# A change to a kernel

A Trainium2 kernel in Tile for eight cores. Each change is traced through the code before it is run; then its result is given, and at the end why.

## The inputs

From the reference program:

~~~python
D_MODEL = 1024
BATCH = 1
SEQ = 1024
DEPTH = 2
N_META = 16
BLOCK_Q = 128
N_A_LAYERS = DEPTH // 2
N_B_LAYERS = DEPTH - N_A_LAYERS
SB_HEADS = 16
SB_HEAD_DIM = D_MODEL // SB_HEADS
DIFF_HEADS = 8
DIFF_QK_DIM = D_MODEL // DIFF_HEADS // 2
DIFF_V_DIM = 2 * DIFF_QK_DIM
ROPE_DIM = DIFF_QK_DIM // 4
ROPE_THETA = 500000.0
D_FF = 4 * D_MODEL
EPS = 1e-6
kernel_name = "yoco_stickbreak_diffattn_hybrid"
_drawn_inputs = setup_float32
def setup_float32(seed: int = 0) -> dict:
    key = jax.random.key(0)
    ks = jax.random.split(key, 20)
    nrm = jax.random.normal
    f32 = jnp.float32
    def w(k, shape, fan_in):
        return nrm(k, shape, f32) * fan_in ** -0.5
    def gain(k, shape):
        return 1.0 + 0.05 * nrm(k, shape, f32)
    return {
        "x": nrm(ks[0], (BATCH, SEQ, D_MODEL), f32),
        "meta_tokens": nrm(ks[1], (N_META, D_MODEL), f32),
        "a_norm_g": gain(ks[2], (N_A_LAYERS, D_MODEL)),
        "a_w_qkv": w(ks[3], (N_A_LAYERS, D_MODEL, 3 * D_MODEL), D_MODEL),
        "a_w_o": w(ks[4], (N_A_LAYERS, D_MODEL, D_MODEL), D_MODEL),
        "kv_norm_g": gain(ks[5], (D_MODEL,)),
        "kv_w": w(ks[6], (D_MODEL, DIFF_HEADS * (2 * DIFF_QK_DIM + DIFF_V_DIM)), D_MODEL),
        "kv_k_norm_g": gain(ks[7], (2, DIFF_QK_DIM)),
        "b_norm_g": gain(ks[8], (N_B_LAYERS, D_MODEL)),
        "b_w_q": w(ks[9], (N_B_LAYERS, D_MODEL, DIFF_HEADS * 2 * DIFF_QK_DIM), D_MODEL),
        "b_q_norm_g": gain(ks[10], (N_B_LAYERS, 2, DIFF_QK_DIM)),
        "b_lambda": 0.1 * nrm(ks[11], (N_B_LAYERS, 4, DIFF_QK_DIM), f32),
        "b_subln_g": gain(ks[12], (N_B_LAYERS, DIFF_V_DIM)),
        "b_w_o": w(ks[13], (N_B_LAYERS, DIFF_HEADS * DIFF_V_DIM, D_MODEL), DIFF_HEADS * DIFF_V_DIM),
        "mlp_norm_g": gain(ks[14], (DEPTH, D_MODEL)),
        "mlp_w_in": w(ks[15], (DEPTH, D_MODEL, D_FF), D_MODEL),
        "mlp_w_out": w(ks[16], (DEPTH, D_FF, D_MODEL), D_FF),
    }
def setup_float32(seed=0):
    import zlib
    import numpy as np
    out = dict(_drawn_inputs(seed))
    spreads = {}
    factors = {'kv_k_norm_g': 5.485, 'b_norm_g': 6.253, 'b_q_norm_g': 4.932, 'b_subln_g': 3.261}
    for name, (base, spread) in spreads.items():
        noise = np.random.default_rng([zlib.crc32(name.encode()), seed]).standard_normal(out[name].shape)
        drawn = base * np.exp(spread * noise) if base else spread * noise
        out[name] = __import__('jax').numpy.asarray(drawn.astype(out[name].dtype))
    for name, factor in factors.items():
        out[name] = (out[name] * factor).astype(out[name].dtype)
    return out
def setup_inputs():
    return {k: jnp.asarray(v).astype(jnp.bfloat16) for k, v in setup_float32(0).items()}
~~~

## The kernel

This version passes the check below.

~~~python
import math
from contextlib import ExitStack
import numpy as np
import ml_dtypes
import concourse.bass as bass
from concourse import mybir
D = 1024
NM = 16
LAM_INIT = 0.8 - 0.6 * math.exp(-0.3)
EPS = 1e-6
CORES = ("core_a", "core_b", "hbm")
GROUPS = [list(range(8))]
STARTS = [0, 272, 528, 784]
SIZES = [272, 256, 256, 256]
NEG = -1e30
def input_shard_spec():
    return {
        "a_w_o": (None, CORES, None),
        "b_w_o": (None, CORES, None),
        "mlp_w_in": (None, None, CORES),
        "mlp_w_out": (None, CORES, None),
        "b_w_q": (None, None, CORES),
    }
def _consts():
    i = np.arange(128)
    k, q = i[:, None], i[None, :]
    ident = (k == q).astype(np.float32)
    tri = -(k >= q).astype(np.float32)
    nones = -np.ones((128, 128), np.float32)
    rot = np.zeros((128, 128), np.float32)
    for s in (0, 64):
        for d in range(8):
            rot[s + d + 8, s + d] = -1.0
            rot[s + d, s + d + 8] = 1.0
    half = 8
    inv = np.power(np.float32(500000.0), -np.arange(0, 16, 2, dtype=np.float32) / np.float32(16)).astype(np.float32)
    ang = np.arange(1040, dtype=np.float32)[:, None] * inv[None, :]
    c, s_ = np.cos(ang).T, np.sin(ang).T
    cos = np.ones((128, 1040), np.float32)
    sin = np.zeros((128, 1040), np.float32)
    for s in (0, 64):
        for o in (0, half):
            cos[s + o : s + o + 8] = c
            sin[s + o : s + o + 8] = s_
    maskA = np.where(k >= q, NEG, 0.0)
    triM = np.zeros((128, 128), np.float32)
    nM = np.zeros((2, 128, 128), np.float32)
    maskM = np.zeros((128, 128), np.float32)
    for hh in range(2):
        m = slice(32 * hh, 32 * hh + 16)
        triM[m, m] = tri[:16, :16]
        nM[hh, :, m] = -1.0
        maskM[m, :16] = maskA[:16, :16]
    f16 = np.concatenate([ident, tri, nones, triM, nM[0], nM[1], rot, cos, sin], 1).astype(np.float16)
    maskB = np.where(q > k, NEG, 0.0)
    on1024 = np.full((128, 128), 1.0 / 1024)
    on128 = np.full((128, 128), 1.0 / 128)
    blk = ((k // 64) == (q // 64)) / 64.0
    b16 = np.concatenate([ident, maskA, maskM, maskB, on1024, on128, blk], 1).astype(ml_dtypes.bfloat16)
    return f16, b16
def kernel(tc, ins, outs):
    nc = tc.nc
    F32, F16, BF = mybir.dt.float32, mybir.dt.float16, mybir.dt.bfloat16
    ACT = mybir.ActivationFunctionType
    ALU = mybir.AluOpType
    AX = mybir.AxisListType
    out = outs[0]
    x = ins["x"]
    f16np, b16np = _consts()
    cf_d = nc.inline_tensor(f16np, name="cf16")
    cb_d = nc.inline_tensor(b16np, name="cb16")
    fin_d = [nc.dram_tensor("finbuf%d" % c, [256, D], BF) for c in range(4)]
    with ExitStack() as st:
        wp = st.enter_context(tc.sbuf_pool(name="wp", bufs=1))
        sp = st.enter_context(tc.sbuf_pool(name="sp", bufs=2))
        ps = st.enter_context(tc.psum_pool(name="ps", bufs=2))
        cur = ["x"]
        def T(pe, fn, act=0.0, dve=0.0, par=False, serial=False, sig=None, lat=0.0, deps=()):
            return dict(pe=pe, fn=fn, act=act, dve=dve, par=par, serial=serial, sig=sig, lat=lat, deps=list(deps))
        def bank(shape, dt, nm):
            return ps.tile(shape, dt, name=nm + "_" + cur[0], tag="mm", bufs=3)
        def mm_psum():
            return bank([128, 512], F32, "mm")
        nc.scalar.preload_act_table_set("natural_log_exp_and_others")
        cf = wp.tile([128, f16np.shape[1]], F16, name="cf")
        cb = wp.tile([128, b16np.shape[1]], BF, name="cb")
        NF = 7 * 128
        idf, tri, nones, triM, nM0, nM1, rot = (cf[:, 128 * j : 128 * j + 128] for j in range(7))
        cos, sin = cf[:, NF : NF + 1040], cf[:, NF + 1040 : NF + 2080]
        idb, maskA, maskM, maskB, on1024, on128, blk = (cb[:, 128 * j : 128 * j + 128] for j in range(7))
        scr = nc.dram_tensor("scr", [8, 16], F16)
        n_pace = [0]
        def pace(ap):
            nc.sync.dma_start(out=scr[n_pace[0] : n_pace[0] + 1, :], in_=ap)
            n_pace[0] += 1
        def gvec(ap, n, name):
            t = wp.tile([128, n], BF, name=name + "b")
            with nc.allow_non_contiguous_dma("gain"):
                nc.sync.dma_start(out=t[:], in_=ap)
            return t
        def load_w3(dst, j, ap):
            nc.sync.dma_start(out=dst[:, j], in_=ap.rearrange("(c p) f -> p c f", p=128))
        xr = wp.tile([128, D], BF, name="xr")
        mr = wp.tile([2, D], BF, name="mr")
        pid = nc.sync.partition_id()
        for c in range(4):
            nc.sync.dma_start(out=xr[32 * c : 32 * c + 32, :], in_=x[0, bass.ds(pid * 32 + 256 * c, 32), :])
        nc.sync.dma_start(out=mr[:], in_=ins["meta_tokens"][bass.ds(pid * 2, 2), :])
        nc.sync.dma_start(out=cf[:, 0:NF], in_=cf_d[:, 0:NF])
        wqkv = wp.tile([128, 3, 8, 128], BF, name="wqkv", tag="wqkv")
        ga = gvec(ins["a_norm_g"][0].rearrange("(c p) -> p c", p=128), 8, "ga")
        for j in range(3):
            load_w3(wqkv, j, ins["a_w_qkv"][0, :, bass.ds(pid * 128 + 1024 * j, 128)])
        nc.sync.dma_start(out=cb[:], in_=cb_d[:, :])
        wo, win, wout = [], [], []
        for l in range(2):
            wo.append(wp.tile([128, D], BF, name="wo%d" % l))
            win.append(wp.tile([128, 8, 512], BF, name="win%d" % l))
            wout.append(wp.tile([128, 4, D], BF, name="wout%d" % l))
        def load_win(l):
            for q in range(4):
                nc.sync.dma_start(
                    out=win[l][:, 2 * q : 2 * q + 2],
                    in_=ins["mlp_w_in"][l, 256 * q : 256 * q + 256].rearrange("(c p) f -> p c f", p=128),
                )
        def load_wout(l):
            for q in range(4):
                nc.sync.dma_start(out=wout[l][:, q], in_=ins["mlp_w_out"][l, 128 * q : 128 * q + 128, :])
        eps_t = wp.tile([128, 1], F32, name="eps_t")
        nc.vector.memset(eps_t[:], EPS)
        ln8_t = wp.tile([128, 1], F32, name="ln8_t")
        nc.vector.memset(ln8_t[:], -math.log(8.0))
        OFF = [0, 34, 66, 98]
        RS = [34, 32, 32, 32]
        hA = wp.tile([128, 8, 130], F32, name="hA")
        yTs = {}
        def hview(c, l):
            o = OFF[c] + (2 if c == 0 and l == 1 else 0)
            return hA[:, :, o : OFF[c] + RS[c]]
        def perm(ap, r=34):
            v = ap.rearrange("p (R r) -> p R r", r=r)
            return v[:, :, 0:2], v[:, :, 2:r]
        def stage0():
            cur[0] = "stage0"
            ss = sp.tile([128, 2], F32, name="ss", tag="ss", bufs=1)
            nc.vector.memset(ss[:], 1.0)
            junk = sp.tile([128, D], BF, name="junk", tag="junk", bufs=1)
            nc.scalar.activation(junk[:], xr[:], ACT.Square, accum_out=ss[:, 0:1])
            nc.vector.scalar_tensor_tensor(junk[0:2], mr[:], 1.0, mr[:], ALU.mult, ALU.mult, accum_out=ss[0:2, 1:2])
            lnv = sp.tile([128, 2], F32, name="lnv", tag="lnv", bufs=1)
            nc.scalar.activation(lnv[:], ss[:], ACT.Ln, bias=eps_t[:], scale=1.0 / D)
            rs = sp.tile([128, 2], F32, name="rs0", tag="rs0", bufs=1)
            nc.scalar.activation(rs[:], lnv[:], ACT.Exp, scale=-0.5)
            xn = sp.tile([128, D], F16, name="xn", tag="xn", bufs=1)
            nc.vector.tensor_scalar(xn[:], xr[:], rs[:, 0:1], None, ALU.mult)
            mn = sp.tile([2, D], F16, name="mn", tag="mn", bufs=1)
            nc.vector.tensor_scalar(mn[:], mr[:], rs[0:2, 1:2], None, ALU.mult)
            ptm = bank([128, 8, 2], F16, "ptm")
            pt = bank([128, 8, 128], F16, "pt")
            for d in range(8):
                nc.tensor.transpose(pt[:, d, :], xn[:, 128 * d : 128 * d + 128], idf)
            for d in range(8):
                nc.tensor.transpose(ptm[:, d, :], mn[:, 128 * d : 128 * d + 128], idf[:2, :2])
            ys = [sp.tile([128, 8, RS[c]], F16, name="y%d" % c, tag="y%d" % c, bufs=1) for c in range(4)]
            yt = [sp.tile([128, 8, 8, RS[c]], F16, name="yT%d" % c, tag="yT%d" % c, bufs=1) for c in range(4)]
            gab = ga[:].unsqueeze(2)
            for c in range(4):
                m = 2 if c == 0 else 0
                nc.vector.tensor_tensor(ys[c][:, :, m:], pt[:, :, 32 * c : 32 * c + 32], gab.broadcast_to([128, 8, 32]), ALU.mult)
                if c == 0:
                    nc.vector.tensor_tensor(ys[0][:, :, 0:2], ptm[:], gab.broadcast_to([128, 8, 2]), ALU.mult)
                with tc.collective(replica_groups=GROUPS, shared_outs=[yt[c][:]], sems=1, stream="c%d" % c) as cc:
                    (recv,) = cc.sems
                    inc = cc.remote_dma_broadcast_einops(yt[c][:], ys[c][:], remote_sem=recv, repeat="R p c r -> S p c R r")
                    cc.wait_inc(recv, inc, acquire=[yt[c][:]])
                yTs[c] = yt[c][:].rearrange("p c R r -> p c (R r)")
            pace(ys[3][0:1, 0, 0:16])
        def stage0b():
            cur[0] = "stage0b"
            pt = bank([128, 8, 128], BF, "pth")
            pm = bank([128, 8, 2], BF, "ptmh")
            for d in range(8):
                nc.tensor.transpose(pm[:, d, :], mr[:, 128 * d : 128 * d + 128], idb[:2, :2])
                nc.tensor.transpose(pt[:, d, :], xr[:, 128 * d : 128 * d + 128], idb)
            nc.vector.tensor_copy(hA[:, :, 0:2], pm[:])
            nc.vector.tensor_copy(hA[:, :, 2:130], pt[:])
        qT = wp.tile([128, 1040], F16, name="qT")
        kP = wp.tile([128, 2, 1040], F16, name="kP")
        vP = wp.tile([128, 9, 256], F16, name="vP")
        kM = wp.tile([128, 128], F16, name="kM")
        vM = wp.tile([128, 128], F16, name="vM")
        xM = wp.tile([128, 8, 48], F16, name="xM")
        nc.gpsimd.memset(kP[64:128, 0, :], 0.0)
        nc.gpsimd.memset(kP[0:64, 1, :], 0.0)
        nc.gpsimd.memset(vP[:], 0.0)
        nc.gpsimd.memset(kM[:], 0.0)
        nc.gpsimd.memset(vM[:], 0.0)
        nc.gpsimd.memset(xM[:], 0.0)
        KT = [(0, 16)] + [(16 + 128 * i, 128) for i in range(8)]
        CT = [[0, 1, 2], [3, 4], [5, 6], [7, 8]]
        def vcols(c, d, t):
            if c:
                o = KT[t][0] - STARTS[c]
                return yTs[c][:, d, o : o + 128]
            return yP[0][:, d, KT[t][0] : KT[t][0] + KT[t][1]]
        yP = [None]
        def in_order():
            yP[0] = sp.tile([128, 8, 272], F16, name="yP", tag="yP", bufs=1)
            v = yTs[0].rearrange("p c (R r) -> p c R r", r=34)
            nc.vector.tensor_copy(yP[0][:, :, 0:16].rearrange("p c (R r) -> p c R r", R=8), v[:, :, :, 0:2])
            nc.vector.tensor_copy(yP[0][:, :, 16:272].rearrange("p c (R r) -> p c R r", R=8), v[:, :, :, 2:34])
        def qkvA(c):
            P, n = STARTS[c], SIZES[c]
            L = []
            def proj(j):
                xT = yTs[c]
                p = mm_psum()
                for d in range(8):
                    nc.tensor.matmul(p[:, :n], wqkv[:, j, d], xT[:, d, :], start=d == 0, stop=d == 7)
                if c:
                    return [(P, n, p[:, :n])]
                m, xx = perm(p[:, :n])
                return [(0, 16, m), (16, 256, xx)]
            def dst(ap, src):
                return ap if c else ap.rearrange("p (R r) -> p R r", R=8)
            def fq():
                cur[0] = "qkvA_%d" % c
                for o, w, src in proj(0):
                    nc.vector.tensor_scalar(dst(qT[:, o : o + w], src), src, 0.125, None, ALU.mult)
            def fk():
                cur[0] = "qkvA_%d" % c
                for o, w, src in proj(1):
                    nc.vector.tensor_copy(dst(kP[0:64, 0, o : o + w], src), src[0:64])
                    nc.vector.tensor_copy(dst(kP[64:128, 1, o : o + w], src), src[64:128])
                if c == 0:
                    for hh in range(2):
                        nc.vector.tensor_copy(kM[:, 32 * hh : 32 * hh + 16], kP[:, hh, 0:16])
            def fv(t):
                def f():
                    cur[0] = "qkvA_%d" % c
                    pv = mm_psum()
                    if t == 0:
                        for hh in range(2):
                            nc.vector.tensor_copy(
                                xM[:, :, 32 * hh : 32 * hh + 16].rearrange("p c (R r) -> p c R r", r=2),
                                yTs[0].rearrange("p c (R r) -> p c R r", r=34)[:, :, :, 0:2],
                            )
                        for d in range(8):
                            nc.tensor.matmul(pv[:48, :128], xM[:, d, :], wqkv[:, 2, d], start=d == 0, stop=d == 7)
                        for hh in range(2):
                            nc.vector.tensor_copy(
                                vM[32 * hh : 32 * hh + 16, 64 * hh : 64 * hh + 64],
                                pv[32 * hh : 32 * hh + 16, 64 * hh : 64 * hh + 64],
                            )
                        return
                    for d in range(8):
                        nc.tensor.matmul(pv[:, :128], vcols(c, d, t), wqkv[:, 2, d], start=d == 0, stop=d == 7)
                    nc.vector.tensor_copy(
                        vP[:, t, :].rearrange("p (a b) -> p a b", b=64)[:, 0:4:3, :],
                        pv[:, :128].rearrange("p (a b) -> p a b", b=64),
                    )
                return f
            L.append(T(1.15, fq, dve=0.5))
            L.append(T(1.15, fk, dve=0.8))
            if c == 0:
                L.append(T(0, in_order, dve=0.7))
            for t in CT[c][::-1]:
                L.append(T(0.57, fv(t), dve=0.25))
            return L
        items = []
        for c in range(4):
            for t in range(CT[c][-1], -1, -1):
                items.append((c, t))
        st_ = {}
        oTs = {}
        acc_cur = {}
        def a1(i):
            c, t = items[i]
            cur[0] = "attnA_%d" % c
            P, n = STARTS[c], SIZES[c]
            kp, kn = KT[t]
            S = ps.tile([128, 512], F32, name="S_" + cur[0], tag="S", bufs=4)
            if t == 0:
                nc.tensor.matmul(S[:, :n], kM[:], qT[:, P : P + n], start=True, stop=True, skip_group_check=True)
                if c == 0:
                    nc.tensor.matmul(S[:, :16], idb, maskM[:, :16], start=False, stop=True, skip_group_check=True)
                v = dict(S=S, lo=0, w=n, S2=S[:, :n], dims=1)
            else:
                lo = max(kp - P, 0)
                w = n - lo
                for hh in range(2):
                    o = hh * w
                    nc.tensor.matmul(S[:, o : o + w], kP[:, hh, kp : kp + 128], qT[:, P + lo : P + n], start=hh == 0, stop=True, skip_group_check=True)
                    if kp >= P:
                        nc.tensor.matmul(S[:, o : o + 128], idb, maskA, start=False, stop=True, skip_group_check=True)
                v = dict(S=S, lo=lo, w=w, S2=S[:, : 2 * w], dims=2)
            st_[i] = v
            m = v["w"] * v["dims"]
            e = sp.tile([128, 512], F32, name="e", tag="e", bufs=4)
            v["e"], v["m"] = e, m
        def a_exp(i):
            v = st_[i]
            nc.scalar.activation(v["e"][:, : v["m"]], v["S2"], ACT.Exp)
            nc.vector.tensor_scalar(v["e"][:, : v["m"]], v["e"][:, : v["m"]], 2.0**60, None, ALU.min)
        def a_ln(i):
            v = st_[i]
            m = v["m"]
            nc.scalar.activation(v["e"][:, :m], v["e"][:, :m], ACT.Ln, bias=1.0)
            s = sp.tile([128, 512], F16, name="spt", tag="spt", bufs=4)
            nc.vector.tensor_tensor(s[:, :m], v["S2"], v["e"][:, :m], ALU.max)
            v["sp"] = s
        def a3(i):
            c, t = items[i]
            cur[0] = "attnA_%d" % c
            v = st_[i]
            S, w, lo, s = v["S"], v["w"], v["lo"], v["sp"]
            n = SIZES[c]
            a, alo = acc_cur.get(c, (None, None))
            if t == 0:
                nc.tensor.matmul(S[:, :n], triM, s[:, :n], start=False, stop=True, skip_group_check=True)
                aw = n - alo
                for hh in range(2):
                    nc.tensor.matmul(S[:, alo:n], (nM0, nM1)[hh], a[:, hh * aw : hh * aw + aw], start=False, stop=True, skip_group_check=True)
            else:
                nc.tensor.matmul(S[:, : 2 * w], tri, s[:, : 2 * w], start=False, stop=True, skip_group_check=True)
                if a is not None:
                    aw = n - alo
                    S3 = S[:, : 2 * w].rearrange("p (h w) -> p h w", h=2)
                    nc.tensor.matmul(
                        S3[:, :, alo - lo : w], nones, a[:, : 2 * aw].rearrange("p (h w) -> p h w", h=2),
                        start=False, stop=True, skip_group_check=True,
                    )
                    na = sp.tile([128, 512], F16, name="na", tag="na", bufs=3)
                    na3 = na[:, : 2 * w].rearrange("p (h w) -> p h w", h=2)
                    s3 = s[:, : 2 * w].rearrange("p (h w) -> p h w", h=2)
                    if alo > lo:
                        nc.gpsimd.tensor_copy(na3[:, :, : alo - lo], s3[:, :, : alo - lo])
                    nc.vector.tensor_tensor(
                        na3[:, :, alo - lo :], a[:, : 2 * aw].rearrange("p (h w) -> p h w", h=2), s3[:, :, alo - lo :], ALU.add
                    )
                    acc_cur[c] = (na, lo)
                else:
                    acc_cur[c] = (s, lo)
            wT = sp.tile([128, 512], F16, name="wT", tag="wT", bufs=3)
            nc.scalar.activation(wT[:, : v["m"]], v["S2"], ACT.Exp)
            v["wT"] = wT
        def a4(i):
            c, t = items[i]
            cur[0] = "attnA_%d" % c
            v = st_.pop(i)
            n, w, lo = SIZES[c], v["w"], v["lo"]
            first = t == CT[c][-1]
            if first:
                v_o = ps.tile([128, 512], F32, name="o_" + cur[0], tag="acc", bufs=1)
                oTs["ps"] = v_o
            acc_o = oTs["ps"]
            if t == 0:
                nc.tensor.matmul(acc_o[:, :n], vM[:], v["wT"][:, :n], start=False, stop=True, skip_group_check=True)
                oT = sp.tile([128, 272], F16, name="oT", tag="oT", bufs=2)
                if c:
                    nc.vector.tensor_copy(oT[:, :n], acc_o[:, :n])
                else:
                    m, xx = perm(oT[:])
                    nc.vector.tensor_copy(m, acc_o[:, 0:16].rearrange("p (R r) -> p R r", R=8))
                    nc.vector.tensor_copy(xx, acc_o[:, 16:272].rearrange("p (R r) -> p R r", R=8))
                oTs[c] = oT
            else:
                for hh in range(2):
                    nc.tensor.matmul(
                        acc_o[:, lo:n], vP[:, t, 128 * hh : 128 * hh + 128], v["wT"][:, hh * w : hh * w + w],
                        start=first and hh == 0, stop=True, skip_group_check=True,
                    )
        NI = len(items)
        def a_iter(i):
            def fn():
                if 0 <= i + 3 < NI:
                    a1(i + 3)
                if 0 <= i + 2 < NI:
                    a_exp(i + 2)
                if 0 <= i + 1 < NI:
                    a_ln(i + 1)
                if 0 <= i < NI:
                    a3(i)
                if 0 <= i - 1 < NI:
                    a4(i - 1)
            def cols(k):
                if not 0 <= k < NI:
                    return 0
                c, t = items[k]
                return SIZES[c] * (1 if t == 0 else 2) - (2 * max(KT[t][0] - STARTS[c], 0) if t else 0)
            pe = (cols(i + 3) + 2 * cols(i) + cols(i - 1)) / 1950.0
            act = sum(cols(i + k) / 1200.0 + 0.07 for k in (0, 1, 2))
            k = min(max(i + 3, 0), NI - 1)
            sig = None
            if 0 <= i - 1 < NI and items[i - 1][1] == 0:
                sig = "oT0_%d" % items[i - 1][0]
            return T(pe, fn, act=act, dve=act * 0.9, par=True, deps=["qkvA%d" % items[k][0]], sig=sig, lat=0.3)
        evac_i = [0]
        def evac_rs(dst, src):
            evac_i[0] += 1
            if evac_i[0] % 2:
                nc.scalar.copy(dst, src)
            else:
                nc.vector.tensor_copy(dst, src)
        def rows(c, l):
            return 32 if l == 1 else RS[c]
        rd = {}
        rsrcs = {}
        def reduce_scatter(c, rsrc, r):
            rdst = sp.tile([128, 8 * r], F16, name="rdst%d" % c, tag="rdst%d" % c, bufs=1)
            with tc.collective(replica_groups=GROUPS, shared_outs=[rdst[:]], shared_ins=[rsrc[:]], sems=1, stream="c%d" % c) as cc:
                (recv,) = cc.sems
                inc = cc.remote_dma_broadcast_einops(
                    rdst[:], rsrc[:], remote_sem=recv, reduce="R p S f -> S p f", op=ALU.add
                )
                cc.wait_inc(recv, inc, acquire=[rdst[:]], acquire_for_writing=[rsrc[:]])
            return rdst
        def norm_gather(c, l, g, name):
            r = rows(c, l)
            def fn():
                cur[0] = "norm" + name
                rdst = rd.pop(c)
                h = hview(c, l)
                y = sp.tile([128, 8, r], F16, name="y%d" % c, tag="y%d" % c, bufs=1)
                yT = sp.tile([128, 8, 8, r], F16, name="yT%d" % c, tag="yT%d" % c, bufs=1)
                with tc.collective(replica_groups=GROUPS, shared_outs=[yT[:]], sems=1, stream="c%d" % c) as cc:
                    nc.vector.tensor_tensor(h, h, rdst[:].rearrange("p (c r) -> p c r", c=8), ALU.add)
                    sq = sp.tile([128, 8, 34], BF, name="sq", tag="sq")
                    nc.scalar.activation(sq[:, :, :r], h, ACT.Square)
                    if g is not None:
                        hg = sp.tile([128, 8, 34], F32, name="hg", tag="hg")
                        nc.vector.tensor_tensor(hg[:, :, :r], h, g().unsqueeze(2).broadcast_to([128, 8, r]), ALU.mult)
                    pm = mm_psum()
                    for d in range(8):
                        nc.tensor.matmul(pm[:, :r], on1024, sq[:, d, :r], start=d == 0, stop=d == 7)
                    lnv = sp.tile([128, 34], F32, name="lnr", tag="lnr")
                    nc.scalar.activation(lnv[:, :r], pm[:, :r], ACT.Ln, bias=eps_t[:])
                    rstd = sp.tile([128, 34], F32, name="rstd", tag="rstd")
                    nc.scalar.activation(rstd[:, :r], lnv[:, :r], ACT.Exp, scale=-0.5)
                    src = h if g is None else hg[:, :, :r]
                    nc.vector.tensor_tensor(y[:], src, rstd[:, :r].unsqueeze(1).broadcast_to([128, 8, r]), ALU.mult)
                    (recv,) = cc.sems
                    inc = cc.remote_dma_broadcast_einops(yT[:], y[:], remote_sem=recv, repeat="R p c r -> S p c R r")
                    cc.wait_inc(recv, inc, acquire=[yT[:]])
                yTs[c] = yT[:].rearrange("p c R r -> p c (R r)")
            return [T(0.5, fn, sig="y" + name, lat=4.5)]
        def out_tiles(c, l, name, cost, mm, extra=None):
            r = rows(c, l)
            n = 8 * r
            per = 2 if n <= 256 else 1
            L = []
            def f(g):
                def fn():
                    cur[0] = name
                    if g == 0:
                        rsrcs[c] = sp.tile([128, 8, 8 * r], F16, name="rsrc%d" % c, tag="rsrc%d" % c, bufs=1)
                    p = mm_psum()
                    for b in range(per):
                        mm(p[:, b * n : b * n + n], g * per + b)
                    dst = rsrcs[c][:].rearrange("p S (c r) -> p c S r", c=8)[:, g * per : g * per + per]
                    evac_rs(dst, p[:, : per * n].rearrange("p (c S r) -> p c S r", c=per, S=8))
                    if g == 8 // per - 1:
                        rd[c] = reduce_scatter(c, rsrcs[c], r)
                return fn
            for g in range(8 // per):
                L.append(T(cost * per, f(g), act=0.25 * per, dve=0.3 * per, sig="rs_" + name if g == 8 // per - 1 else None, lat=5.0))
            return L
        def proj_o(c, l):
            n = 8 * rows(c, l)
            def mm(p, d):
                nc.tensor.matmul(p, wo[l][:, 128 * d : 128 * d + 128], oTs[c][:, :n], start=True, stop=True)
            return out_tiles(c, l, "proj%d_%d" % (l, c), 0.135, mm)
        def mlp(c, l):
            n = 8 * rows(c, l)
            L = []
            hids = {}
            def fin(m):
                def fn():
                    cur[0] = "mlp%d_%d" % (l, c)
                    if m == 0:
                        hids[0] = sp.tile([128, 4, 272], F16, name="hid", tag="hid")
                    hid = hids[0]
                    p = mm_psum()
                    for d in range(8):
                        nc.tensor.matmul(p[:, :n], win[l][:, d, 128 * m : 128 * m + 128], yTs[c][:, d, :], start=d == 0, stop=d == 7)
                    rl = sp.tile([128, 272], F16, name="rl", tag="rl", bufs=3)
                    nc.scalar.activation(rl[:, :n], p[:, :n], ACT.Relu)
                    nc.vector.tensor_tensor(hid[:, m, :n], rl[:, :n], rl[:, :n], ALU.mult)
                return fn
            for m in range(4):
                L.append(T(1.1, fin(m), act=0.3, dve=0.2))
            def mm(p, d):
                for m in range(4):
                    nc.tensor.matmul(p, wout[l][:, m, 128 * d : 128 * d + 128], hids[0][:, m, :n], start=m == 0, stop=m == 3)
            return L + out_tiles(c, l, "mlp%d_%d" % (l, c), 0.54, mm)
        kB = wp.tile([128, 1040], F16, name="kB")
        vB = wp.tile([128, 9, 128], F16, name="vB")
        qB = wp.tile([128, 2, 1040], F16, name="qB")
        nc.gpsimd.memset(qB[64:128, 0, :], 0.0)
        nc.gpsimd.memset(qB[0:64, 1, :], 0.0)
        WB = {}
        def normrope(c, j):
            P, n = (16, 256) if c == 0 and j == 2 else (STARTS[c], SIZES[c])
            v = {}
            def f1():
                cur[0] = "qkvB_%d" % c
                g2 = gl["q2" if j == 2 else "k2"]
                p = mm_psum()
                for d in range(8):
                    rhs = yTs[c][:, d, :] if c or j == 0 else perm(yTs[c][:, d, :])[1]
                    nc.tensor.matmul(p[:, :n], WB["w"][:, j, d], rhs, start=d == 0, stop=d == 7)
                qg = sp.tile([128, 272], F16, name="qg", tag="qg")
                sq = sp.tile([128, 272], BF, name="sq2", tag="sq2")
                if c or j:
                    parts = [(qg[:, :n], sq[:, :n], p[:, :n])]
                else:
                    m, xx = perm(p[:, :n])
                    parts = [
                        tuple(a[:, lo:hi].rearrange("p (R r) -> p R r", R=8) for a in (qg, sq)) + (v_,)
                        for lo, hi, v_ in ((0, 16, m), (16, 272, xx))
                    ]
                for dq, ds_, src in parts:
                    nc.vector.tensor_scalar(dq, src, g2[:], None, ALU.mult)
                    nc.scalar.activation(ds_, src, ACT.Square)
                v["qg"], v["sq"] = qg, sq
            def f2():
                cur[0] = "qkvB_%d" % c
                qg, sq = v["qg"], v["sq"]
                pr = mm_psum()
                nc.tensor.matmul(pr[:, :n], rot, qg[:, :n], start=True, stop=True)
                pm = mm_psum()
                nc.tensor.matmul(pm[:, :n], blk, sq[:, :n], start=True, stop=True)
                lnv = sp.tile([128, 272], F32, name="lnq", tag="lnq")
                nc.scalar.activation(lnv[:, :n], pm[:, :n], ACT.Ln, bias=eps_t[:])
                if j == 2:
                    nc.scalar.activation(lnv[:, :n], lnv[:, :n], ACT.Exp, scale=-0.5, bias=ln8_t[:])
                else:
                    nc.scalar.activation(lnv[:, :n], lnv[:, :n], ACT.Exp, scale=-0.5)
                nc.vector.tensor_tensor(qg[:, :n], qg[:, :n], cos[:, P : P + n], ALU.mult)
                t2 = sp.tile([128, 272], F16, name="t2", tag="t2")
                nc.vector.tensor_tensor(t2[:, :n], pr[:, :n], sin[:, P : P + n], ALU.mult)
                t3 = sp.tile([128, 272], F32, name="t3", tag="t3", bufs=1)
                nc.vector.tensor_tensor(t3[:, :n], qg[:, :n], t2[:, :n], ALU.add)
                if j == 2:
                    for s in range(2):
                        h = slice(64 * s, 64 * s + 64)
                        nc.vector.tensor_tensor(qB[h, s, P : P + n], t3[h, :n], lnv[h, :n], ALU.mult)
                else:
                    nc.vector.tensor_tensor(kB[:, P : P + n], t3[:, :n], lnv[:, :n], ALU.mult)
            return T(1.1, f1, act=0.35, dve=0.35), T(0.3, f2, act=0.7, dve=1.0, serial=True)
        def qkvB(c):
            P = STARTS[c]
            k1, k2 = normrope(c, 0)
            q1, q2 = normrope(c, 2)
            def fv(t):
                def fn():
                    cur[0] = "qkvB_%d" % c
                    kp, kn = KT[t]
                    pv = mm_psum()
                    for d in range(8):
                        nc.tensor.matmul(pv[:kn, :128], vcols(c, d, t), WB["w"][:, 1, d], start=d == 0, stop=d == 7)
                    nc.vector.tensor_copy(vB[:kn, t, :], pv[:kn, :128])
                return T(0.57, fn, dve=0.2)
            vs = [fv(t) for t in CT[c]]
            return [k1, q1, k2] + ([T(0, in_order, dve=0.7)] if c == 0 else []) + vs[:1] + [q2] + vs[1:]
        nlam = wp.tile([128, 1], F32, name="nlam")
        gsl = wp.tile([128, 1], F32, name="gsl")
        def attnB(c):
            P, n = STARTS[c], SIZES[c]
            V = {0: {}, 1: {}}
            box = {}
            def b1(u):
                def fn():
                    cur[0] = "attnB_%d" % c
                    v = V[u]
                    t = 2 * c + u
                    qp = 16 + 128 * t
                    nk = 16 + 128 * (t + 1)
                    pieces = []
                    hi = nk
                    while hi > 0:
                        lo = max(0, hi - 512)
                        pieces.append((lo, hi))
                        hi = lo
                    Ssb = sp.tile([128, 2, 1040], F32, name="Ssb", tag="Ssb", bufs=2)
                    mx = sp.tile([128, 2, 4], F32, name="mx", tag="mx")
                    for ip, (lo, hi) in enumerate(pieces):
                        w = hi - lo
                        for s in range(2):
                            S = ps.tile([128, 512], F32, name="S_" + cur[0], tag="S", bufs=4)
                            nc.tensor.matmul(S[:, :w], qB[:, s, qp : qp + 128], kB[:, lo:hi], start=True, stop=True, skip_group_check=True)
                            if ip == 0:
                                nc.tensor.matmul(S[:, w - 128 : w], idb, maskB, start=False, stop=True, skip_group_check=True)
                            nc.vector.tensor_scalar(
                                Ssb[:, s, lo:hi], S[:, :w], 1.0, -3e38, ALU.mult, ALU.max, accum_out=mx[:, s, ip : ip + 1]
                            )
                    nm = sp.tile([128, 2], F32, name="nm", tag="nm")
                    nc.vector.tensor_reduce(nm[:], mx[:, :, : len(pieces)], axis=AX.X, op=ALU.max, negate=True)
                    pt = sp.tile([128, 2, 1040], F16, name="pt16", tag="pt16")
                    ds = sp.tile([128, 2], F32, name="ds", tag="ds")
                    for s in range(2):
                        nc.scalar.activation(pt[:, s, :nk], Ssb[:, s, :nk], ACT.Exp, bias=nm[:, s : s + 1], accum_out=ds[:, s : s + 1])
                    v.update(pt=pt, ds=ds, nk=nk, t=t)
                nk = 16 + 128 * (2 * c + u + 1)
                return T(2 * nk / 1950.0 + 0.1, fn, act=2 * nk / 1200.0 + 0.4, dve=2 * nk / 960.0 + 0.4)
            def b3(u):
                def fn():
                    cur[0] = "attnB_%d" % c
                    v = V[u]
                    pt, ds, nk = v["pt"], v["ds"], v["nk"]
                    rc = sp.tile([128, 2], F32, name="rc", tag="rc")
                    nc.vector.reciprocal(rc[:], ds[:])
                    nc.vector.tensor_tensor(rc[:, 1:2], rc[:, 1:2], nlam[:], ALU.mult)
                    for s in range(2):
                        nc.vector.tensor_scalar(pt[:, s, :nk], pt[:, s, :nk], rc[:, s : s + 1], None, ALU.mult)
                    wq = sp.tile([128, 1040], F16, name="wq", tag="wq")
                    nc.vector.tensor_tensor(wq[:, :nk], pt[:, 0, :nk], pt[:, 1, :nk], ALU.add)
                    v["wq"] = wq
                return T(0, fn, dve=(16 + 128 * (2 * c + u + 1)) / 960.0 + 0.4)
            def b4(u):
                def fn():
                    cur[0] = "attnB_%d" % c
                    v = V[u]
                    t, wq = v["t"], v["wq"]
                    wT = sp.tile([128, 9, 128], F16, name="wTB", tag="wTB")
                    ptr = bank([128, 8, 128], F16, "ptr")
                    for j in range(t + 1):
                        nc.tensor.transpose(ptr[:, j, :], wq[:, 16 + 128 * j : 144 + 128 * j], idf)
                    nc.scalar.copy(wT[:, 1 : t + 2, :], ptr[:, : t + 1, :])
                    ptm = bank([128, 8, 128], F16, "ptm")
                    nc.tensor.transpose(ptm[:16, 0, :], wq[:, 0:16], idf)
                    nc.vector.tensor_copy(wT[:16, 0, :], ptm[:16, 0, :])
                    v["wT"] = wT
                return T(0.07 * (2 * c + u + 2), fn, act=0.11 * (2 * c + u + 2), dve=0.1, serial=True)
            def b5(u):
                def fn():
                    cur[0] = "attnB_%d" % c
                    v = V[u]
                    t, wT = v["t"], v["wT"]
                    if u == 0:
                        box["acc"] = ps.tile([128, 512], F32, name="o_" + cur[0], tag="acc", bufs=1)
                    acc_o = box["acc"]
                    order = list(range(1, t + 2)) + [0]
                    for j in order:
                        kn = KT[j][1]
                        nc.tensor.matmul(
                            acc_o[:, 128 * u : 128 * u + 128], vB[:kn, j, :], wT[:kn, j, :],
                            start=j == 1, stop=j == 0, skip_group_check=True,
                        )
                return T(0.07 * (2 * c + u + 2), fn)
            def b6():
                cur[0] = "attnB_%d" % c
                acc_o = box["acc"]
                sq = sp.tile([128, 256], BF, name="sqo", tag="sqo")
                nc.scalar.activation(sq[:], acc_o[:, :256], ACT.Square)
                pm = mm_psum()
                nc.tensor.matmul(pm[:, :256], on128, sq[:], start=True, stop=True)
                lnv = sp.tile([128, 256], F32, name="lno", tag="lnq")
                nc.scalar.activation(lnv[:], pm[:, :256], ACT.Ln, bias=eps_t[:])
                nc.scalar.activation(lnv[:], lnv[:], ACT.Exp, scale=-0.5)
                oT = sp.tile([128, 272], F16, name="oT", tag="oT", bufs=2)
                nc.vector.scalar_tensor_tensor(oT[:, :256], acc_o[:, :256], gsl[:], lnv[:], ALU.mult, ALU.mult)
                oTs[c] = oT
            return [b1(0), b1(1), b3(0), b4(0), b3(1), b5(0), b4(1), b5(1), T(0.2, b6, act=0.9, dve=0.4, sig="oT1_%d" % c, lat=0.3)]
        def finish(c):
            def fn():
                cur[0] = "finish_%d" % c
                rdst = rd.pop(c)
                hb = sp.tile([128, 8, 32], BF, name="hb", tag="hb")
                fd = fin_d[c]
                with tc.collective(replica_groups=GROUPS, shared_outs=[fd[:, :]], sems=1, stream="c%d" % c) as cc:
                    nc.vector.tensor_tensor(hb[:], hview(c, 1), rdst[:].rearrange("p (c r) -> p c r", c=8), ALU.add)
                    pt = bank([128, 8, 128], BF, "ptf")
                    for d in range(8):
                        nc.tensor.transpose(pt[:32, d, :], hb[:, d, :], idb)
                    fin = sp.tile([32, D], BF, name="fin", tag="fin")
                    nc.vector.tensor_copy(fin[:], pt[:32].rearrange("p c f -> p (c f)"))
                    (recv,) = cc.sems
                    inc = cc.remote_dma_broadcast_einops(fd[:, :], fin[:], remote_sem=recv, repeat="R r f -> S (R r) f")
                    cc.wait_inc(recv, inc, acquire=[fd[:, :]])
                nc.sync.dma_start(out=out[0, 256 * c : 256 * c + 256, :], in_=fd[:, :])
            return [T(0.7, fn)]
        gm = [None, None]
        gl = {}
        def loads0():
            nc.sync.dma_start(out=wo[0][:], in_=ins["a_w_o"][0])
            gm[0] = gvec(ins["mlp_norm_g"][0].rearrange("(c p) -> p c", p=128), 8, "gm0")
            pace(kP[0:1, 0, 0:16])
            load_win(0)
            load_wout(0)
            nc.sync.dma_start(out=cf[:, NF:], in_=cf_d[:, NF:])
            gl["kv"] = gvec(ins["kv_norm_g"].rearrange("(c p) -> p c", p=128), 8, "gkv")
            gl["b"] = gvec(ins["b_norm_g"][0].rearrange("(c p) -> p c", p=128), 8, "gb")
            gl["k2"] = gvec(ins["kv_k_norm_g"].rearrange("s (d o) -> (s d) o", o=1), 1, "gk2")
            gl["q2"] = gvec(ins["b_q_norm_g"][0].rearrange("s (d o) -> (s d) o", o=1), 1, "gq2")
            gl["sub"] = gvec(ins["b_subln_g"][0].rearrange("(d o) -> d o", o=1), 1, "gsub")
            gm[1] = gvec(ins["mlp_norm_g"][1].rearrange("(c p) -> p c", p=128), 8, "gm1")
            gl["lam"] = wp.tile([128, 4, 64], BF, name="lamt")
            nc.sync.dma_start(out=gl["lam"][:], in_=ins["b_lambda"][0:1].broadcast_to([128, 4, 64]))
        def loads1():
            pace(oTs[1][0:1, 0:16])
            w = WB["w"] = wp.tile([128, 3, 8, 128], F16, name="wkv")
            load_w3(w.bitcast(BF) if 0 else w[:].bitcast(BF), 0, ins["kv_w"][:, bass.ds(pid * 128, 128)])
            load_w3(w[:].bitcast(BF), 1, ins["kv_w"][:, bass.ds(pid * 128 + 1024, 128)])
            load_w3(w[:].bitcast(BF), 2, ins["b_w_q"][0])
            nc.sync.dma_start(out=wo[1][:], in_=ins["b_w_o"][0])
        def fold(j):
            def fn():
                w, g = WB["w"], gl["b" if j == 2 else "kv"]
                nc.gpsimd.tensor_tensor(w[:, j], w[:, j].bitcast(BF), g[:].unsqueeze(2).broadcast_to([128, 8, 128]), ALU.mult)
            return T(0, fn, sig="wkv" if j == 2 else None)
        def loads2():
            pace(oTs[2][0:1, 0:16])
            load_win(1)
            load_wout(1)
        def lam():
            lpr = wp.tile([128, 2, 64], F32, name="lpr")
            l4 = gl["lam"][:].rearrange("p (a b) d -> p a b d", b=2)
            nc.vector.tensor_tensor(lpr[:], l4[:, :, 0, :], l4[:, :, 1, :], ALU.mult)
            lsm = wp.tile([128, 2], F32, name="lsm")
            nc.vector.tensor_reduce(lsm[:], lpr[:], axis=AX.X, op=ALU.add)
            lex = wp.tile([128, 2], F32, name="lex")
            nc.scalar.activation(lex[:], lsm[:], ACT.Exp)
            nc.vector.tensor_tensor(nlam[:], lex[:, 1:2], lex[:, 0:1], ALU.subtract)
            nc.vector.tensor_scalar(nlam[:], nlam[:], -LAM_INIT, None, ALU.add)
            nc.vector.tensor_scalar(gsl[:], gl["sub"][:], 1.0 - LAM_INIT, None, ALU.mult)
        streams = []
        def add(prio, L, deps=(), sig=None, lat=0.3):
            if sig is not None:
                L[-1]["sig"], L[-1]["lat"] = sig, lat
            streams.append(dict(prio=prio, L=L, i=0, ready=0.0, deps=list(deps)))
        stage0()
        for c in range(4):
            add(10 + c, qkvA(c), ["x%d" % c], sig="qkvA%d" % c)
        add(20, [a_iter(i) for i in range(-3, NI + 1)])
        add(5, [T(0.7, stage0b, dve=1.3, sig="h")], ["qkvA0"])
        add(0, [T(0, loads0, sig="l0")], ["qkvA0"])
        add(0, [T(0, loads1, sig="l1")], ["oT0_1"])
        add(0, [T(0, loads2, sig="l2")], ["oT0_2"])
        add(1, [fold(0), fold(1), fold(2)], ["l1"], lat=8)
        add(1, [T(0, lam, sig="lam")], ["oT0_3", "l0"])
        for c in range(4):
            k = "%d" % c
            add(30 + c, proj_o(c, 0), ["oT0_" + k, "l0"])
            add(29 + c / 10, norm_gather(c, 0, lambda: gm[0][:], "a" + k), ["rs_proj0_" + k, "h"])
            add(50 + c, mlp(c, 0), ["ya" + k])
            add(28 + c / 10, norm_gather(c, 0, None, "b" + k), ["rs_mlp0_" + k])
            add(60 + c, qkvB(c), ["yb" + k, "wkv"], sig="qkvB" + k)
            add(70 + c, attnB(c), ["qkvB%d" % j for j in range(c + 1)] + ["lam"])
            add(27 + c / 10, proj_o(c, 1), ["oT1_" + k])
            add(26 + c / 10, norm_gather(c, 1, lambda: gm[1][:], "c" + k), ["rs_proj1_" + k])
            add(80 + c, mlp(c, 1), ["yc" + k, "l2"])
            add(90 + c, finish(c), ["rs_mlp1_" + k])
        sigs = {"x%d" % c: 1.6 * c for c in range(4)}
        t = A = V = 0.0
        left = [s_ for s_ in streams if s_["L"]]
        while left:
            best = None
            for s_ in left:
                th = s_["L"][s_["i"]]
                need = th["deps"] + (s_["deps"] if s_["i"] == 0 else [])
                if any(d not in sigs for d in need):
                    continue
                r = max([s_["ready"]] + [sigs[d] for d in need])
                key = (max(r - t, 0.0), s_["prio"])
                if best is None or key < best[0]:
                    best = (key, s_, th, r)
            _, s_, th, r = best
            t = max(t, r)
            th["fn"]()
            e = t + th["pe"]
            b0 = t if th["par"] else e
            if th["act"]:
                A = max(A, b0) + th["act"]
            if th["dve"]:
                V = max(V, b0) + th["dve"]
            done = max([e] + [A] * (th["act"] > 0) + [V] * (th["dve"] > 0))
            t = e
            s_["i"] += 1
            nxt = s_["L"][s_["i"]] if s_["i"] < len(s_["L"]) else None
            s_["ready"] = done + 0.2 if th["par"] or (nxt and nxt["serial"]) else max(e, done - 1.5)
            if th["sig"]:
                sigs[th["sig"]] = done + th["lat"]
            if nxt is None:
                left.remove(s_)
~~~

## The check

Each version is built for the chip and then run in the instruction-level simulator with its race detector on. The run must end, and the outputs must be finite and agree with the reference within bounds. A version can fail by a data race, a semaphore race, a deadlock, NaN or inf, wrong values, a read of memory that it has not written, or a refusal by the build. The simulator fills memory that was never written with NaN and refuses most reads of bytes that still belong to an earlier tile. Tile gives a tile its slot at its first write; tiles of one tag take their slots in the order in which the code first writes them, while other ready work may be reordered; a deadlock over slots is found when the kernel is built.

## Change 1, to the kernel above

~~~diff
--- before.py
+++ after.py
@@ -74,6 +74,8 @@
         wp = st.enter_context(tc.sbuf_pool(name="wp", bufs=1))
         sp = st.enter_context(tc.sbuf_pool(name="sp", bufs=2))
         ps = st.enter_context(tc.psum_pool(name="ps", bufs=2))
+        ET = mybir.EngineType
+        st.enter_context(tc.manual_schedule(engines={ET.PE, ET.Activation, ET.DVE, ET.SP}))
         cur = ["x"]
         def T(pe, fn, act=0.0, dve=0.0, par=False, serial=False, sig=None, lat=0.0, deps=()):
             return dict(pe=pe, fn=fn, act=act, dve=dve, par=par, serial=serial, sig=sig, lat=lat, deps=list(deps))
@@ -631,7 +633,7 @@
                     nc.tensor.transpose(ptm[:16, 0, :], wq[:, 0:16], idf)
                     nc.vector.tensor_copy(wT[:16, 0, :], ptm[:16, 0, :])
                     v["wT"] = wT
-                return T(0.07 * (2 * c + u + 2), fn, act=0.11 * (2 * c + u + 2), dve=0.1, serial=True)
+                return T(0.07 * (2 * c + u + 2), fn, act=0.11 * (2 * c + u + 2), dve=0.1, serial=True, sig="aB%d" % c if u else None)
             def b5(u):
                 def fn():
                     cur[0] = "attnB_%d" % c
@@ -743,13 +745,13 @@
             k = "%d" % c
             add(30 + c, proj_o(c, 0), ["oT0_" + k, "l0"])
             add(29 + c / 10, norm_gather(c, 0, lambda: gm[0][:], "a" + k), ["rs_proj0_" + k, "h"])
-            add(50 + c, mlp(c, 0), ["ya" + k])
+            add(50 + c, mlp(c, 0), ["ya" + k] + ["!rs_mlp0_%d" % (c - 1)] * (c > 0))
             add(28 + c / 10, norm_gather(c, 0, None, "b" + k), ["rs_mlp0_" + k])
-            add(60 + c, qkvB(c), ["yb" + k, "wkv"], sig="qkvB" + k)
-            add(70 + c, attnB(c), ["qkvB%d" % j for j in range(c + 1)] + ["lam"])
+            add(60 + c, qkvB(c), ["yb" + k, "wkv"] + ["!qkvB%d" % (c - 1)] * (c > 0), sig="qkvB" + k)
+            add(70 + c, attnB(c), ["qkvB%d" % j for j in range(c + 1)] + ["lam"] + ["!aB%d" % (c - 1)] * (c > 0))
             add(27 + c / 10, proj_o(c, 1), ["oT1_" + k])
             add(26 + c / 10, norm_gather(c, 1, lambda: gm[1][:], "c" + k), ["rs_proj1_" + k])
-            add(80 + c, mlp(c, 1), ["yc" + k, "l2"])
+            add(80 + c, mlp(c, 1), ["yc" + k, "l2"] + ["!rs_mlp1_%d" % (c - 1)] * (c > 0))
             add(90 + c, finish(c), ["rs_mlp1_" + k])
         sigs = {"x%d" % c: 1.6 * c for c in range(4)}
         t = A = V = 0.0
@@ -759,9 +761,9 @@
             for s_ in left:
                 th = s_["L"][s_["i"]]
                 need = th["deps"] + (s_["deps"] if s_["i"] == 0 else [])
-                if any(d not in sigs for d in need):
+                if any(d.lstrip("!") not in sigs for d in need):
                     continue
-                r = max([s_["ready"]] + [sigs[d] for d in need])
+                r = max([s_["ready"]] + [sigs[d] for d in need if d[0] != "!"])
                 key = (max(r - t, 0.0), s_["prio"])
                 if best is None or key < best[0]:
                     best = (key, s_, th, r)
~~~

### Trace

1. The hunks, in order.
 - Hunk 1: enters `tc.manual_schedule(engines={ET.PE, ET.Activation, ET.DVE, ET.SP})` after the pools. It touches the queue order of four engines for the whole kernel, and so every pool tag, every collective and the sync-queue DMAs. GpSimd is not in the set.
 - Hunk 2: `b4(1)` now raises the signal `aB<c>`. It touches only the Python dict `sigs`.
 - Hunk 3: adds "!" dependencies `mlp(c,l)` after `rs_mlp<l>_<c-1>`, `qkvB(c)` after `qkvB<c-1>`, `attnB(c)` after `aB<c-1>`. It changes trace order for tags hid, rl, qg, sq2, Ssb, pt16, ds, wq, wTB, acc.
 - Hunk 4: the Python list scheduler strips "!" for the presence test and leaves those names out of the ready time.

2. Hunks 2 to 4: can the Python scheduler run dry (`best` is None)?
 - `rs_mlp0_0` comes from the last task of `out_tiles(c, l, "mlp%d_%d" ...)` through `sig="rs_" + name`.
 - `qkvB0` is set by `add(..., sig=...)`. `aB0` is set in `if th["sig"]` after `b4(1)`; `lat=0.0` by default.
 - Each new edge points from chunk c to c-1, so the graph stays acyclic. For c=0, `[...] * (c > 0)` is the empty list.
 - `r = max([s_["ready"]] + [...])` is never empty. `lstrip("!")` leaves plain names intact. The loop ends.

3. Hunk 1, meaning. The definition of `manual_schedule` is not among the printed lines. Read by its name and argument, the four engines keep traced order. The Trainium skill, PSUM — Partial Sum Buffer, states that ScalarE and VectorE queues are strict FIFO and matmuls run in program order. A deadlock then arises where a tile's first write needs a slot whose release depends on a reader traced later on the same fixed engine. The following steps test each tag for that.

4. Tag hid (pool bufs=2). `hids[0] = sp.tile(... tag="hid")` is written by `fin(0..3)` and read by the last `out_tiles` matmuls. With the new edge, `mlp(c,0)` starts only after the last task of `mlp(c-1,0)` is traced, so one layer-0 hid is open at a time, and likewise one layer-1 hid. At worst `mlp(3,0)` and `mlp(0,1)` overlap: two tiles, two slots. rl (bufs=3) is read in its own task. Closed.

5. Tags qg and sq2 (bufs=2). The list is `[k1, q1, k2, ..., q2, ...]`: k1 takes slot 0, q1 slot 1, k2 and q2 hold the last readers. `qkvB(c)` begins only after the whole `qkvB(c-1)` is traced, so the third tile always follows both readers. lnq is shared with `b6`, but both uses are written and read inside one task. t2, t3 likewise.

6. attnB tags (bufs=2), list `[b1(0), b1(1), b3(0), b4(0), b3(1), b5(0), b4(1), b5(1), b6]`.
 - Ssb, mx, nm: born and finished within `b1`.
 - pt16, ds: two tiles per chunk, last read in `b3(0)`, `b3(1)`, both before `b4(1)`, which gates `b1(0)` of c+1.
 - wq: read in `b4(0)`, `b4(1)`; free in trace order by the gate.
 - wTB: c's second tile is read by `b5(1)`, after the gate. Chunk c+1's `b4(0)` reuses the slot of c's first tile, read in `b5(0)`. Its `b4(1)` needs `b5(1)` of c traced earlier.
 - acc (bufs=1): `b5(0)` of c+1 needs `b6` of c traced earlier.
 Could c+1 run five tasks before c runs two? After `b4(1)`, `ready = max(e, done - 1.5)`, with `done` the A and V clocks at that point. Chunk c has priority 70+c against 71+c and wins whenever ready. `b4(0)` is `serial`, so after `b3(0)` of c+1 its ready is V+0.2, where V has grown by two `b1` tasks; that exceeds c's ready. So `b5(1)` of c precedes `b4(0)` of c+1. After `b5(1)` (no act, no dve) ready is `e`, and `b6` wins at once over c+1. Both orders hold.

7. acc between layers. `attnB(0)` needs `lam`, which needs `oT0_3`, raised by the task holding the last `a4` with its `tensor_copy(oT[:, :n], acc_o[:, :n])`. Inside attention A, `a4` of t=0 for chunk c precedes the first `a4` of c+1. One slot suffices.

8. Attention A software pipeline. Task i runs a1(i+3), a_exp(i+2), a_ln(i+1), a3(i), a4(i-1).
 - S (bufs=4): a1(i+3) takes the slot of S(i-1), last read by `activation(wT..., v["S2"], ACT.Exp)` in a3(i-1), one task earlier. For i=1: S4 reuses S0, read in task 0.
 - e (bufs=4): first written in a_exp, finished in a_ln one task later.
 - spt (bufs=4): s(i+1) written in task i; s as accumulator is last read in a3(i+2). At most three live.
 - na (3) and wT (3): two live each.
 No write precedes the release it needs.

9. oT (bufs=2). oT of c+2 is written in `a4` and needs `proj_o(c,0)` traced, which needs `oT0_c` and `l0`. `proj_o` has priority 30+c, below the attention stream's 20, but `a_iter` is `par` with ready `done + 0.2` while t advances only by `pe`, so each iteration leaves a gap. Chunk 2 spans 7 iterations, chunk 1 five; `proj_o(0,0)` has 8 tasks of 0.135. They fit long before oT2. `pace(oTs[1]...)` reads oT1 in `loads1` at priority 0, right after `oT0_1`. In layer 1, `proj_o(c,1)` has priority 27 against 70+, and oT1_c+2 comes a whole attnB later. The layer-0 oT2 and oT3 are read by `proj_o(2,0)`, `proj_o(3,0)`, at priority 32/33, against the long chain to `b6(0)`. No exact run of the clock is done; the margins are wide.

10. yP (bufs=1): the second `in_order` comes in `qkvB(0)`, after all qkvA readers. Per-chunk tags y, yT, rsrc, rdst follow a chain within one chunk. mm (bufs=3): each task reads its banks itself; `stage0` holds two, `stage0b` two, `f2` two, `b4` two.

11. SP order. `pace(ys[3]...)` follows its writer. `loads0` is traced after `qkvA0`, and `pace(kP...)` waits on an earlier-traced copy. Every consumer of win, wout, gm, gl follows `l0`, `l1` or `l2`: `norm_gather a` follows `proj_o`, which needs `l0`. The `finish` stores wait on collectives traced earlier. All waits point backward in trace order.

12. Collectives. All eight cores trace the same order, and each `wait_inc` follows its own send. The engine that carries the sends and waits is not printed. GpSimd keeps free order, with memsets, `fold` and the `na3` copy depending only on earlier-traced producers. No new access, operand or tile is added, and Tile still draws data edges.

13. Weighing. The arithmetic is unchanged and no memory grows. The remaining danger is a slot deadlock under fixed order, with unseen handling of collectives behind it. The riskiest access is the first matmul into acc in `b5(0)` of chunk c+1, closed by `sig="aB%d" % c` with the priority `70 + c` and the serial `b4`. The version should pass.

Verdict before the run: it passes the check (chance of passing: 66 in 100).

### Result

The version passed the check.

## Why change 1 passed

A near version deadlocked:

~~~text
concourse.bass_interp.DeadlockException: Deadlock detected!
Tile qg_1469 (needed by I-1471, InstTensorScalarPtr from kernel.py::525) is waiting for a slot of tag 'qg' (without tag= or offset=, a tile's tag is its name) of pool 'sp' (bufs=2); all of that tag's slots are held by qg_1441, qg_1456.
Tile mm_mlp0_3_1487 (needed by I-1488, InstMatmult from kernel.py::487) is waiting for a slot of tag 'mm' of pool 'ps' (bufs=3); all of that tag's slots are held by mm_qkvB_0_1473, mm_qkvB_0_1475, mm_qkvB_1_1460.
If the tiles on a line above must be live at the same time, raise bufs= for their tag or give some of them another tag.
[cut]
~~~

From that version to this one:

~~~diff
--- before.py
+++ after.py
@@ -634,5 +634,5 @@
                     nc.vector.tensor_copy(wT[:16, 0, :], ptm[:16, 0, :])
                     v["wT"] = wT
-                return T(0.07 * (2 * c + u + 2), fn, act=0.11 * (2 * c + u + 2), dve=0.1, serial=True)
+                return T(0.07 * (2 * c + u + 2), fn, act=0.11 * (2 * c + u + 2), dve=0.1, serial=True, sig="aB%d" % c if u else None)
             def b5(u):
                 def fn():
@@ -746,11 +746,11 @@
             add(30 + c, proj_o(c, 0), ["oT0_" + k, "l0"])
             add(29 + c / 10, norm_gather(c, 0, lambda: gm[0][:], "a" + k), ["rs_proj0_" + k, "h"])
-            add(50 + c, mlp(c, 0), ["ya" + k])
+            add(50 + c, mlp(c, 0), ["ya" + k] + ["!rs_mlp0_%d" % (c - 1)] * (c > 0))
             add(28 + c / 10, norm_gather(c, 0, None, "b" + k), ["rs_mlp0_" + k])
-            add(60 + c, qkvB(c), ["yb" + k, "wkv"], sig="qkvB" + k)
-            add(70 + c, attnB(c), ["qkvB%d" % j for j in range(c + 1)] + ["lam"])
+            add(60 + c, qkvB(c), ["yb" + k, "wkv"] + ["!qkvB%d" % (c - 1)] * (c > 0), sig="qkvB" + k)
+            add(70 + c, attnB(c), ["qkvB%d" % j for j in range(c + 1)] + ["lam"] + ["!aB%d" % (c - 1)] * (c > 0))
             add(27 + c / 10, proj_o(c, 1), ["oT1_" + k])
             add(26 + c / 10, norm_gather(c, 1, lambda: gm[1][:], "c" + k), ["rs_proj1_" + k])
-            add(80 + c, mlp(c, 1), ["yc" + k, "l2"])
+            add(80 + c, mlp(c, 1), ["yc" + k, "l2"] + ["!rs_mlp1_%d" % (c - 1)] * (c > 0))
             add(90 + c, finish(c), ["rs_mlp1_" + k])
         sigs = {"x%d" % c: 1.6 * c for c in range(4)}
@@ -762,7 +762,7 @@
                 th = s_["L"][s_["i"]]
                 need = th["deps"] + (s_["deps"] if s_["i"] == 0 else [])
-                if any(d not in sigs for d in need):
+                if any(d.lstrip("!") not in sigs for d in need):
                     continue
-                r = max([s_["ready"]] + [sigs[d] for d in need])
+                r = max([s_["ready"]] + [sigs[d] for d in need if d[0] != "!"])
                 key = (max(r - t, 0.0), s_["prio"])
                 if best is None or key < best[0]:
~~~

The rule comes from the code and the near version's message. Under `tc.manual_schedule`, a tile's first write on a listed engine must be traced after the last reader of the tile whose slot it takes, where that reader is on the same engine. In the kernel before the change Tile could run later ready work first, which protected the same lines.

The weakest place is `qg` (bufs=2). `qkvB(c)` opens two tiles in `k1` and `q1`, and only `k2` and `q2` release them. The edge `["!qkvB%d" % (c - 1)] * (c > 0)`, read through `d.lstrip("!")`, keeps `qkvB(c)` from being traced until all of `qkvB(c-1)` is, so no third tile opens early.

The near version lacks that edge. There `mm_qkvB_1_1460` is numbered before `mm_qkvB_0_1473` and `mm_qkvB_0_1475`: chunk 1's `f1` was traced before chunk 0's `f2`. I-1471, the `tensor_scalar(dq, src, g2[:], ...)` into `qg_1469`, waits for a slot held by `qg_1441` and `qg_1456`, which the numbering places in chunk 0's `k1` and `q1`: both come before chunk 0's `k2`, and too few numbers lie between them for an `f2`. Their last VectorE access, `tensor_tensor(t3[:, :n], qg[:, :n], t2[:, :n], ALU.add)`, stands behind I-1471 in the fixed order. The three `mm` banks stay held, so `mm_mlp0_3_1487` stalls as a consequence. A slot deadlock is found at build and gives no program.

The `!rs_mlp` edges guard `hid` the same way; a failure without them alone is not shown.

On a chip. No chip run of this version is shown, and a pass in the simulator leaves that open.

The trace in hindsight. Step 5 decided it: two `qg` slots, two tiles per chunk, and `qkvB(c)` gated on the whole of `qkvB(c-1)`. Step 13 named `acc` as the riskiest access; the near version's deadlock was on `qg`.

Step 3 rested on a guess about the unprinted `manual_schedule`; the near version's message fits that reading. Steps 6 and 9 argued `wTB`, `acc` and `oT` from priorities without running the clock; the pass settles them for this trace order only. Step 12's doubt closes: `cc.wait_inc` by default executes nothing and holds no engine, and this core's later accesses of the buffers in `acquire=`, and later writes of those in `acquire_for_writing=`, wait for the count.

To carry over. When a change fixes engines to traced order, count for each pool tag whose tiles live across tasks how many are open at each first write, against `bufs`. Then find the line that keeps the next chunk's write behind the previous chunk's last reader.
